# A change to a kernel

A Trainium2 kernel in Tile for eight cores. Each change is traced through the code before it is run; then its result is given, and at the end why.

## The inputs

From the reference program:

~~~python
D_MODEL = 1024
BATCH = 1
SEQ = 1024
DEPTH = 1
CTX_LEN = 256
GRID_W = 64
EPS = 1e-6
SSD_EXPAND = 2
D_INNER = SSD_EXPAND * D_MODEL
HEAD_DIM = 64
N_HEADS = D_INNER // HEAD_DIM
N_GROUPS = 8
HEADS_PER_GROUP = N_HEADS // N_GROUPS
D_STATE = 128
D_CONV = 5
CHUNK = 128
DT_MIN = 1e-3
DT_MAX = 1e-1
GS = N_GROUPS * D_STATE
CONV_DIM = D_INNER + 2 * GS
FFT_WIDTH = D_MODEL
FFT_GROUPS = 8
FFT_GROUP_DIM = FFT_WIDTH // FFT_GROUPS
N_BRANCH = 2
DT_START = CONV_DIM
Z_START = DT_START + 2 * N_HEADS
FFT_START = Z_START + D_INNER
GATE_START = FFT_START + FFT_WIDTH
IN_WIDTH = GATE_START + N_BRANCH * D_MODEL
SSD_IN_WIDTH = Z_START
D_FF = 256 * ((8 * D_MODEL + 3 * 256 - 1) // (3 * 256))
kernel_name = 'hybrid_ssd_fourier_dit_block'
_first_inputs = setup_float32
_narrow_inputs = setup_float32
~~~

The reference program's inputs, by name, type and shape, before any split over the cores:

~~~text
x: bfloat16 [1, 1024, 1024]
c: bfloat16 [1, 1024]
ctx: bfloat16 [1, 256, 1024]
c_ctx: bfloat16 [1024]
w_ada: bfloat16 [1, 1024, 6144]
b_ada: bfloat16 [1, 6144]
norm1_g: bfloat16 [1, 1024]
w_in: bfloat16 [1, 1024, 9280]
conv_w: bfloat16 [1, 5, 4096]
conv_b: bfloat16 [1, 4096]
dt_bias: bfloat16 [1, 2, 32]
a_log: bfloat16 [1, 2, 32]
d_skip: bfloat16 [1, 32]
ssd_norm_g: bfloat16 [1, 2048]
w_ssd_out: bfloat16 [1, 2048, 1024]
w_fft_out: bfloat16 [1, 1024, 1024]
w_o: bfloat16 [1, 1024, 1024]
norm2_g: bfloat16 [1, 1024]
w_ffn_in: bfloat16 [1, 1024, 5632]
w_ffn_out: bfloat16 [1, 2816, 1024]
final_g: bfloat16 [1024]
~~~

## The kernel

This version passes the check below.

~~~python
import math
from contextlib import ExitStack
import ml_dtypes
import numpy as np
import concourse.bass as bass
from concourse import mybir
from concourse.libnrt import PhysicalAddress, get_dma_mask_from_physical, logical_to_physical_core_id
F32 = mybir.dt.float32
BF = mybir.dt.bfloat16
ACT = mybir.ActivationFunctionType
ALU = mybir.AluOpType
EPS = 1e-6
ALL8 = ("core_a", "core_b", "hbm")
GROUPS = [list(range(8))]
def input_shard_spec():
    return {
        "dt_bias": (None, None, ALL8),
        "a_log": (None, None, ALL8),
        "d_skip": (None, ALL8),
        "ssd_norm_g": (None, ALL8),
    }
def _constants():
    i = np.arange(128)
    eye = np.eye(128)
    uf = (i[:, None] > i[None, :]).astype(float)
    ub = (i[:, None] < i[None, :]).astype(float)
    vf = (i[:, None] <= i[None, :]).astype(float)
    vb = (i[:, None] >= i[None, :]).astype(float)
    ones = np.ones((128, 128))
    def dft(n):
        j = np.arange(n)
        return np.exp(-2j * np.pi * np.outer(j, j) / n) / math.sqrt(n)
    r = np.kron(dft(16), np.eye(8))
    c = dft(128)
    w = np.kron(np.eye(2), dft(64))
    negf, negb = -1e30 * (1 - vf), -1e30 * (1 - vb)
    cols = [eye, uf, ub, vf, vb, ones, r.real, r.imag, c.real, c.imag, -c.imag, c.real, w.real, -w.imag, negf, negb]
    return np.concatenate(cols, axis=1).astype(ml_dtypes.bfloat16)
def kernel(tc, ins, outs):
    nc = tc.nc
    V, S, G, PE, SY = nc.vector, nc.scalar, nc.gpsimd, nc.tensor, nc.sync
    pid = nc.partition_id()
    const_np = _constants()
    cdram = nc.inline_tensor(const_np, name="k_consts")
    KB = 1024
    def dep(later, earlier, sync=True):
        cls = mybir.DependencyClass.Sync if sync else mybir.DependencyClass.NoSync
        tc.add_manual_dep(later.ins, earlier.ins.name, mybir.DependencyInfo(cls, mybir.DependencyReason.DATA), reason="order")
    with ExitStack() as st:
        P = st.enter_context(tc.sbuf_pool(name="persist", bufs=1))
        A = st.enter_context(tc.sbuf_pool(name="arena", bufs=1))
        pm = st.enter_context(tc.psum_pool(name="pm", bufs=2))
        pf = st.enter_context(tc.psum_pool(name="pf", bufs=2))
        pt = st.enter_context(tc.psum_pool(name="pt", bufs=2))
        py = st.enter_context(tc.psum_pool(name="py", bufs=2))
        def mm(name):
            return pm.tile([128, 512], F32, tag="mm", name=name)
        def fil(name):
            return pf.tile([128, 512], F32, tag="fil", name=name)
        def yb(name):
            return py.tile([128, 512], F32, tag="y", name=name)
        def tp(name, shape=(128, 1024), dt=BF):
            return pt.tile(list(shape), dt, tag="tp", name=name)
        def at(shape, dt, name, off, bufs=1):
            return A.tile(list(shape), dt, name=name, offset=off, bufs=bufs)
        crow = P.tile([16, 128], BF, name="crow")
        nrow = P.tile([8, 128], BF, name="nrow")
        bada = P.tile([2, 256], BF, name="bada")
        SY.dma_start(out=crow[0:8, :], in_=ins["c"][0, :].rearrange("(k p) -> k p", p=128))
        S.dma_start(out=crow[8:16, :], in_=ins["c_ctx"][:].rearrange("(k p) -> k p", p=128))
        K = P.tile([128, const_np.shape[1]], BF, name="K")
        SY.dma_start(out=K[:, 0:128], in_=cdram[:, 0:128])
        wa1 = at([128, 8, 256], BF, "wa1", 52 * KB)
        SY.dma_start(out=wa1[:], in_=ins["w_ada"][0, :, bass.ds(pid * 256, 256)].rearrange("(k p) n -> p k n", p=128))
        S.dma_start(out=bada[:, 0:256], in_=ins["b_ada"][0, bass.ds(pid * 256, 256)].partition_broadcast(2))
        S.dma_start(out=nrow[:], in_=ins["norm1_g"][0, :].rearrange("(k p) -> k p", p=128))
        xt = at([128, 10, 1024], BF, "xt", 0)
        def xload(b):
            src = ins["x"][0, 256 * b : 256 * b + 256, :] if b < 4 else ins["ctx"][0]
            return SY.dma_start(out=xt[:, 2 * b : 2 * b + 2, :], in_=src.rearrange("(b p) d -> p b d", p=128))
        xload(0)
        xload(1)
        w1 = at([128, 8, 512], BF, "w1", 94 * KB)
        wz = at([128, 8, 256], BF, "wz", 118 * KB)
        wf = at([128, 8, 128], BF, "wf", 122 * KB)
        wdt_all = at([128, 8, 64], BF, "wdt_all", 60 * KB)
        wdt = at([128, 8, 8], BF, "wdt", 61 * KB)
        def win(dst, c0, n):
            return SY.dma_start(out=dst, in_=ins["w_in"][0, :, c0 if isinstance(c0, slice) else bass.ds(c0, n)]
                                .rearrange("(k p) n -> p k n", p=128))
        prow = P.tile([24, 128], BF, name="prow")
        cw = ins["conv_w"][0]
        cb = ins["conv_b"][0]
        G.dma_start(out=prow[0:5, :], in_=cw[:, bass.ds(pid * 256, 128)])
        G.dma_start(out=prow[5:10, :], in_=cw[:, bass.ds(pid * 256 + 128, 128)])
        G.dma_start(out=prow[10:15, :], in_=cw[:, bass.ds(pid * 128 + 2048, 128)])
        G.dma_start(out=prow[15:20, :], in_=cw[:, bass.ds(pid * 128 + 3072, 128)])
        G.dma_start(out=prow[20:22, :], in_=cb[bass.ds(pid * 256, 256)].rearrange("(b c) -> b c", b=2))
        G.dma_start(out=prow[22:23, :], in_=cb[bass.ds(pid * 128 + 2048, 128)].unsqueeze(0))
        G.dma_start(out=prow[23:24, :], in_=cb[bass.ds(pid * 128 + 3072, 128)].unsqueeze(0))
        dtb = P.tile([128, 8], BF, name="dtb")
        G.dma_start(out=dtb[:], in_=ins["dt_bias"][0].rearrange("d j -> (d j)").partition_broadcast(128))
        alog = P.tile([128, 8], BF, name="alog")
        G.dma_start(out=alog[:], in_=ins["a_log"][0].rearrange("d j -> (d j)").partition_broadcast(128))
        ident = K[:, 0:128]
        idf = P.tile([128, 128], F32, name="idf")
        V.tensor_copy(idf[:], ident)
        epst = P.tile([128, 1], F32, name="epst")
        V.memset(epst[:], EPS)
        mhalf = P.tile([128, 10], F32, name="mhalf")
        V.memset(mhalf[:], -0.5)
        scr = P.tile([16, 128], BF, name="scr")
        S.activation(scr[:], crow[:], ACT.Silu)
        psc = tp("psc", (128, 24))
        PE.transpose(psc[:, 0:16], scr[:], ident[0:16, 0:16])
        scT = P.tile([128, 2, 8], BF, name="scT")
        V.tensor_copy(scT[:].rearrange("p v k -> p (v k)"), psc[:, 0:16])
        modT = P.tile([128, 16, 2], F32, name="modT")
        def modulation(wa, n, c0, rows, blk0, ps, late):
            mrow = P.tile([2, n], F32, name=f"mrow{c0}")
            for k in range(8):
                PE.matmul(ps[0:2, 0:n], scT[:, :, k], wa[:, k, :], start=k == 0, stop=k == 7)
            last = V.tensor_tensor(mrow[:], ps[0:2, 0:n], bada[:, c0 : c0 + n], ALU.add)
            with tc.collective(replica_groups=GROUPS, shared_outs=[rows[:]], sems=1) as cc:
                inc = cc.remote_dma_broadcast_einops(rows[:], mrow[:], remote_sem=cc.sems[0], repeat="R p f -> S p R f")
                cc.wait_inc(cc.sems[0], inc, acquire=[rows[:]])
            rv = rows[:].rearrange("v r (b p) -> v (r b) p", p=128)
            nb = n // 16
            pmod = (fil if late else tp)("pmod")
            pmod = pmod[:, 0 : 2 * nb].rearrange("p (b v) -> p b v", v=2) if late else pmod[:].bitcast(F32)[:, 0 : 2 * nb].rearrange("p (b v) -> p b v", v=2)
            for b in range(nb):
                PE.transpose(pmod[:, b, :], rv[:, b, :], idf[0:2, 0:2])
            V.tensor_copy(modT[:, blk0 : blk0 + nb, :], pmod)
            return last
        rows1 = at([2, 8, 256], F32, "rows1", 44 * KB)
        m1 = modulation(wa1, 256, 0, rows1, 0, mm("ada1"), False)
        pn1 = tp("pn1", (128, 8))
        PE.transpose(pn1[:], nrow[:], ident[0:8, 0:8])
        n1g = P.tile([128, 8], F32, name="n1g")
        V.tensor_copy(n1g[:], pn1[:])
        sc1 = P.tile([128, 8, 2], F32, name="sc1")
        V.scalar_tensor_tensor(sc1[:], modT[:, 8:16, :], 1.0, n1g[:].unsqueeze(2).to_broadcast([128, 8, 2]), ALU.add, ALU.mult)
        after_m1 = win(w1[:, :, 256:384], pid * 128 + 2048, 128)
        dep(after_m1, m1)
        wa2 = at([128, 8, 512], BF, "wa2", 36 * KB)
        seq = [after_m1, win(w1[:, :, 384:512], pid * 128 + 3072, 128), win(w1[:, :, 0:256], pid * 256, 256), xload(2), xload(3), xload(4),
               win(wdt_all[:], slice(4096, 4160), 64),
               SY.dma_start(out=K[:, 128:], in_=cdram[:, 128:]),
               SY.dma_start(out=wa2[:], in_=ins["w_ada"][0, :, bass.ds(pid * 512 + 2048, 512)].rearrange("(k p) n -> p k n", p=128))]
        for e0, e1 in zip(seq[:-1], seq[1:]):
            dep(e1, e0, sync=False)
        wg = [None] * 4
        for i in (2, 3, 0, 1):
            t = at([128, 8, 512], BF, f"wg{i}", (62 + 8 * i) * KB)
            dep(SY.dma_start(out=t[:], in_=ins["w_in"][0, :, 7232 + 512 * i : 7744 + 512 * i].rearrange("(k p) n -> p k n", p=128)), seq[-1], sync=False)
            wg[i] = t
        win(wz[:], pid * 256 + 4160, 256)
        win(wf[:], pid * 128 + 6208, 128)
        xown = P.tile([128, 1024], BF, name="xown")
        SY.dma_start(out=xown[:], in_=ins["x"][0, bass.ds(pid * 128, 128), :])
        fg = P.tile([128, 1024], BF, name="fg")
        SY.dma_start(out=fg[:], in_=ins["final_g"][:].partition_broadcast(128))
        UF, UB, VF, VB, ONES = (K[:, 128 * i : 128 * i + 128] for i in range(1, 6))
        R16, C1, C2 = K[:, 768:1024], K[:, 1024:1280], K[:, 1280:1536]
        WR, WN = K[:, 1536:1664], K[:, 1664:1792]
        NEG = (K[:, 1792:1920], K[:, 1920:2048])
        VD = (VF, VB)
        hT = at([128, 8, 1280], BF, "hT", 124 * KB)
        junk = at([128, 1024], BF, "junk", 56 * KB)
        junk2 = at([128, 1024], BF, "junk2", 58 * KB)
        ss = P.tile([128, 10], F32, name="ss")
        rstd = P.tile([128, 10], F32, name="rstd")
        upad = at([128, 4, 1288], BF, "upad", 102 * KB)
        SEG = ((0, 512, 2), (512, 512, 514), (1024, 256, 1030))
        for b in range(4):
            for z0, z1 in ((0, 2), (1026, 1030), (1286, 1288)):
                V.memset(upad[:, b, z0:z1], 0.0)
        pdt = fil("pdt")
        pows = []
        hev = []
        NORM = ((0, 4, 0, 0), (4, 4, 512, 0), (8, 2, 1024, 1))
        for gi, (b0, nb, t0, vec) in enumerate(NORM):
            for b in range(b0, b0 + nb):
                if b % 2:
                    st_ = S.activation(junk[:], xt[:, b, :], ACT.Square, accum_out=ss[:, b : b + 1])
                else:
                    st_ = V.tensor_tensor_reduce(junk2[:], xt[:, b, :], xt[:, b, :], 1.0, 0.0, ALU.mult, ALU.add, ss[:, b : b + 1])
                if b == 0:
                    dep(st_, m1, sync=False)
                if gi > 0:
                    dep(st_, hev[-8 + 2 + 2 * ((b - b0) // 2) + b % 2], sync=False)
            sl = slice(b0, b0 + nb)
            V.tensor_scalar(ss[:, sl], ss[:, sl], 1.0 / 1024, EPS, ALU.mult, ALU.add)
            pows.append(G.tensor_tensor(rstd[:, sl], ss[:, sl], mhalf[:, 0:nb], ALU.pow))
            for b in range(b0, b0 + nb):
                V.tensor_scalar(xt[:, b, :], xt[:, b, :], rstd[:, b : b + 1], None, ALU.mult)
            for k in range(8):
                ps = tp("xT", (128, 512))
                for b in range(nb):
                    PE.transpose(ps[:, 128 * b : 128 * b + 128], xt[:, b0 + b, 128 * k : 128 * k + 128], ident)
                o = hT[:, k, t0 : t0 + 128 * nb]
                if k % 2:
                    hev.append(S.activation(o, ps[:, 0 : 128 * nb], ACT.Identity, bias=modT[:, k, vec : vec + 1], scale=sc1[:, k, vec : vec + 1]))
                else:
                    hev.append(V.tensor_scalar(o, ps[:, 0 : 128 * nb], sc1[:, k, vec : vec + 1], modT[:, k, vec : vec + 1], ALU.mult, ALU.add))
        def project(gi):
            t0, n, u0 = SEG[gi]
            for b in (2, 3, 0, 1):
                ps = mm("u")
                for k in range(8):
                    PE.matmul(ps[:, 0:n], w1[:, k, 128 * b : 128 * b + 128], hT[:, k, t0 : t0 + n], start=k == 0, stop=k == 7)
                if b % 2 or gi:
                    S.copy(upad[:, b, u0 : u0 + n], ps[:, 0:n])
                else:
                    V.tensor_copy(upad[:, b, u0 : u0 + n], ps[:, 0:n])
        project(0)
        prow2 = P.tile([42, 128], BF, name="prow2")
        dsk = P.tile([2, 2], BF, name="dsk")
        for o, i in ((prow2[0:8, :], ins["norm2_g"][0, :].rearrange("(k p) -> k p", p=128)),
                     (prow2[8:10, :], ins["ssd_norm_g"][0, :].rearrange("(k p) -> k p", p=128)),
                     (prow2[10:42, :], ins["b_ada"][0, 2048:6144].rearrange("(b c) -> b c", b=32)),
                     (dsk[:], ins["d_skip"][0, :].rearrange("(b j) -> b j", b=2))):
            dep(G.dma_start(out=o, in_=i), pows[-1], sync=False)
        ppar = tp("ppar", (128, 64))
        PE.transpose(ppar[:, 0:24], prow[:], ident[0:24, 0:24])
        par = P.tile([128, 24], F32, name="par")
        dep(V.tensor_copy(par[:], ppar[:, 0:24]), hev[-1], sync=False)
        cwt, cbt = par[:, 0:20], par[:, 20:24]
        xbc = at([128, 4, 1280], BF, "xbc", 144 * KB)
        CSEG = ((0, 510, 2), (510, 514, 512), (1024, 256, 1030))
        held = []
        def conv_vec(eng, b, gi):
            t0, n, u0 = CSEG[gi]
            acc = A.tile([128, 514], F32, name="acc", tag=f"acc{b}", offset=20 * KB, bufs=3)
            for i in range(5):
                src = upad[:, b, u0 - 2 + i : u0 - 2 + i + n]
                w = cwt[:, 5 * b + i : 5 * b + i + 1]
                if i == 0:
                    eng.tensor_scalar(acc[:, 0:n], src, w, None, ALU.mult)
                else:
                    eng.scalar_tensor_tensor(acc[:, 0:n], src, w, acc[:, 0:n], ALU.mult, ALU.add)
            held.append((b, t0, n, acc))
        diag = at([128, 15, 128], BF, "diag", 113 * KB)
        for i in range(15):
            V.tensor_scalar(diag[:, i, :], ident, cwt[:, i + 5 * (i // 10) : i + 5 * (i // 10) + 1], None, ALU.mult)
        V.tensor_copy(wdt[:].rearrange("p k (d j) -> p k d j", d=2),
                      wdt_all[:].rearrange("p k (d h) -> p k d h", d=2)[:, :, :, bass.ds(pid * 4, 4)])
        for b in range(10):
            for k in range(8):
                PE.matmul(pdt[:, 8 * b : 8 * b + 8], hT[:, k, 128 * b : 128 * b + 128], wdt[:, k, :], start=k == 0, stop=k == 7)
        raw = P.tile([128, 10, 8], F32, name="raw")
        V.tensor_tensor(raw[:], pdt[:, 0:80].rearrange("p (c e) -> p c e", e=8), dtb[:].unsqueeze(1).to_broadcast([128, 10, 8]), ALU.add)
        pre = S.preload_act_table_set("natural_log_exp_and_others")
        dep(pre, hev[-1], sync=False)
        ab = P.tile([128, 10, 8], F32, name="ab")
        i0 = S.activation(ab[:], raw[:], ACT.Abs)
        dep(i0, pre, sync=False)
        S.activation(ab[:], ab[:], ACT.Exp, scale=-1.0)
        S.activation(ab[:], ab[:], ACT.Ln, bias=1.0)
        dt = P.tile([128, 10, 8], F32, name="dt")
        V.scalar_tensor_tensor(dt[:], raw[:], 0.0, ab[:], ALU.max, ALU.add)
        aneg = P.tile([128, 8], F32, name="aneg")
        i1 = S.activation(aneg[:], alog[:], ACT.Exp)
        dep(i1, i0, sync=False)
        a = P.tile([128, 10, 8], F32, name="a")
        V.scalar_tensor_tensor(a[:], dt[:], -1.0, aneg[:].unsqueeze(1).to_broadcast([128, 10, 8]), ALU.mult, ALU.mult)
        abf = P.tile([128, 10, 8], BF, name="abf")
        V.tensor_copy(abf[:], a[:])
        pdec = tp("pdec", (128, 2, 10, 8), F32)
        PE.matmul(pdec[:, 0, :, 0:4], UF, abf[:, :, 0:4], start=True, stop=True)
        PE.matmul(pdec[:, 0, :, 4:8], UB, abf[:, :, 4:8], start=True, stop=True)
        PE.matmul(pdec[:, 1, :, 0:4], ONES, abf[:, :, 0:4], start=True, stop=True)
        for k in range(10):
            PE.matmul(pdec[:, 1, k, 4:8], ONES, abf[:, 7 - k if k < 8 else k, 4:8], start=True, stop=True)
        dec = P.tile([128, 2, 10, 8], F32, name="dec")
        dexp = S.activation(dec[:], pdec[:, 0:2], ACT.Exp)
        wS = P.tile([128, 10, 8], F32, name="wS")
        wsi = V.tensor_tensor(wS[:], dt[:], dec[:, 0], ALU.mult)
        V.tensor_tensor(wS[:, 8, 0:4], wS[:, 8, 0:4], dec[:, 1, 9, 0:4], ALU.mult)
        V.tensor_tensor(wS[:, 9, 4:8], wS[:, 9, 4:8], dec[:, 1, 8, 4:8], ALU.mult)
        wSb = P.tile([128, 10, 8], BF, name="wSb")
        V.tensor_copy(wSb[:], wS[:])
        decb = P.tile([128, 8, 8], BF, name="decb")
        V.tensor_copy(decb[:], dec[:, 1, 0:8])
        dtb16 = P.tile([128, 8, 8], BF, name="dtb16")
        V.tensor_copy(dtb16[:], dt[:, 0:8])
        for gi in range(3):
            if gi:
                project(gi)
            conv_vec(V, 2, gi)
        def decayed(c):
            av = A.tile([128, 8, 128], BF, name="av", tag="av", offset=58 * KB, bufs=2)
            for d in range(2):
                G.tensor_tensor(av[:, 4 * d : 4 * d + 4, :], VD[d].unsqueeze(1).to_broadcast([128, 4, 128]),
                                abf[:, c, 4 * d : 4 * d + 4].unsqueeze(2).to_broadcast([128, 4, 128]), ALU.mult)
            return av
        avs = [decayed(0), decayed(1)]
        drow = P.tile([2, 2, 64], BF, name="drow")
        dep(V.tensor_copy(drow[:], dsk[:].unsqueeze(2).to_broadcast([2, 2, 64])), wsi, sync=False)
        ppar2 = pf.tile([128, 64], BF, tag="fil", name="ppar2")
        PE.transpose(ppar2[:, 0:42], prow2[:], ident[0:42, 0:42])
        PE.transpose(ppar2[:, 42:44], drow[:].rearrange("b j p -> b (j p)"), ident[0:2, 0:2])
        par2 = P.tile([128, 44], F32, name="par2")
        V.tensor_copy(par2[:], ppar2[:, 0:44])
        n2g, gain, badaT, dskip = par2[:, 0:8], par2[:, 8:10], par2[:, 10:42], par2[:, 42:44]
        ddiag = P.tile([128, 2, 128], BF, name="ddiag")
        for b in range(2):
            V.tensor_scalar(ddiag[:, b, :], ident, dskip[:, b : b + 1], None, ALU.mult)
        pa2 = mm("ada2")
        for b in range(4):
            for k in range(8):
                PE.matmul(pa2[:, b : b + 1], wa2[:, k, 128 * b : 128 * b + 128], scT[:, 0, k : k + 1], start=k == 0, stop=k == 7)
        m2 = P.tile([128, 4], F32, name="m2")
        V.tensor_copy(m2[:], pa2[:, 0:4])
        mod2 = P.tile([128, 8, 4], F32, name="mod2")
        with tc.collective(replica_groups=GROUPS, shared_outs=[mod2[:]], sems=1) as cc:
            inc = cc.remote_dma_broadcast_einops(mod2[:], m2[:], remote_sem=cc.sems[0], repeat="R p f -> S p R f")
            cc.wait_inc(cc.sems[0], inc, acquire=[mod2[:]])
        silus = []
        for b, t0, n, acc in held:
            silus.append(S.activation(xbc[:, b, t0 : t0 + n], acc[:, 0:n], ACT.Silu, bias=cbt[:, b : b + 1]))
            dep(silus[-1], dexp, sync=False)
        def conv_pe(b, g):
            for t0, n, u0 in (SEG[2], SEG[0], SEG[1]):
                ps = mm("cv")
                for i in range(5):
                    PE.matmul(ps[:, 0:n], diag[:, 5 * g + i, :], upad[:, b, u0 - 2 + i : u0 - 2 + i + n], start=i == 0, stop=i == 4)
                silus.append(S.activation(xbc[:, b, t0 : t0 + n], ps[:, 0:n], ACT.Silu, bias=cbt[:, b : b + 1]))
                dep(silus[-1], dexp, sync=False)
        conv_pe(0, 0)
        conv_pe(1, 1)
        def wload(dst, src, n):
            for k in range(0, n, 2):
                SY.dma_start(out=dst[:, k : k + 2, :], in_=src[128 * k : 128 * (k + 2), :].rearrange("(k p) n -> p k n", p=128))
        wfo = at([128, 8, 1024], BF, "wfo", 0)
        wload(wfo, ins["w_fft_out"][0], 8)
        xtk = at([128, 8, 4, 64], BF, "xtk", 16 * KB)
        ent = at([128, 8, 2, 4, 64], BF, "ent", 36 * KB)
        btk, xws = {}, {}
        def tokens(c):
            ps = tp("tok", (128, 384))
            for b in range(3):
                PE.transpose(ps[:, 128 * b : 128 * b + 128], xbc[:, b, 128 * c : 128 * c + 128], ident)
            btk[c] = P.tile([128, 128], BF, name="btk", tag="btk", bufs=10)
            V.tensor_copy(btk[c][:], ps[:, 256:384])
            if c < 8:
                xk = xtk[:, c]
            else:
                xk = P.tile([128, 4, 64], BF, name="xkc", tag="xkc", bufs=2)[:]
            S.copy(xk.rearrange("p j d -> p (j d)"), ps[:, 0:256])
            xws[c] = A.tile([128, 8, 64], BF, name="xw", offset=44 * KB, bufs=10)
            V.tensor_tensor(xws[c][:].rearrange("p (d j) e -> p d j e", d=2), xk.unsqueeze(1).to_broadcast([128, 2, 4, 64]),
                            wSb[:, c, :].rearrange("p (d j) -> p d j", d=2).unsqueeze(3).to_broadcast([128, 2, 4, 64]), ALU.mult)
        def step(i):
            ps = yb("st")
            for d in range(2):
                o = ps[:, 256 * d : 256 * d + 256]
                if i == 0:
                    for w in range(2):
                        PE.matmul(o, btk[8 + w][:], xws[8 + w][:, 4 * d : 4 * d + 4, :], start=w == 0, stop=w == 1)
                else:
                    c = 8 - i if d else i - 1
                    PE.matmul(o, btk[c][:], xws[c][:, 4 * d : 4 * d + 4, :], start=True, stop=True)
            new = ent[:, i].rearrange("p d j e -> p (d j e)")
            if i == 0:
                V.tensor_copy(new, ps[:])
            else:
                old = A.tile([128, 8, 64], BF, name="old", bufs=2, offset=54 * KB)
                V.tensor_tensor(old[:], ent[:, i - 1].rearrange("p d j e -> p (d j) e"), decb[:, i - 1, :].unsqueeze(2).to_broadcast([128, 8, 64]), ALU.mult)
                V.tensor_tensor(new, old[:].rearrange("p a e -> p (a e)"), ps[:], ALU.add)
        for c in (9, 8, 0, 7, 1, 6, 2, 5, 3, 4):
            tokens(c)
        conv_pe(3, 2)
        for i in range(8):
            step(i)
        mods = P.tile([128, 32], F32, name="mods")
        V.tensor_tensor(mods[:], mod2[:].rearrange("p r f -> p (r f)"), badaT, ALU.add)
        g1h = P.tile([128, 8], F32, name="g1h")
        V.tensor_scalar(g1h[:], mods[:, 0:8], 0.5, None, ALU.mult)
        sc2 = P.tile([128, 8], F32, name="sc2")
        V.scalar_tensor_tensor(sc2[:], mods[:, 16:24], 1.0, n2g, ALU.add, ALU.mult)
        hown = P.tile([128, 8, 128], BF, name="hown")
        V.tensor_copy(hown[:], hT[:, :, bass.ds(pid * 128, 128)])
        th = P.tile([128, 16, 128], BF, name="th")
        pre0 = S.preload_act_table_set("exp_and_others")
        dep(pre0, silus[-1], sync=False)
        gtanh, ylast = [], []
        def gates(i, pool):
            ps = pool("g")
            for q in range(4):
                for k in range(8):
                    g_ = PE.matmul(ps[:, 128 * q : 128 * q + 128], wg[i][:, k, 128 * q : 128 * q + 128], hown[:, k, :], start=k == 0, stop=k == 7)
                    if i < 2 and q == k == 0:
                        dep(g_, ylast[-1], sync=False)
            gtanh.append(S.activation(th[:, 4 * i : 4 * i + 4, :].rearrange("p a t -> p (a t)"), ps[:], ACT.Tanh, scale=0.5))
            dep(gtanh[-1], pre0, sync=False)
        gates(2, fil)
        gates(3, fil)
        pxo = pf.tile([128, 1024], BF, tag="fil", name="pxo")
        for k in range(8):
            PE.transpose(pxo[:, 128 * k : 128 * k + 128], xown[:, 128 * k : 128 * k + 128], ident)
        xoT = P.tile([128, 8, 128], BF, name="xoT")
        S.copy(xoT[:].rearrange("p k t -> p (k t)"), pxo[:])
        wso = [at([128, 8, 1024], BF, "wso0", 20 * KB), at([128, 8, 1024], BF, "wso1", 78 * KB)]
        wload(wso[0], ins["w_ssd_out"][0], 8)
        wload(wso[1], ins["w_ssd_out"][0, 1024:2048, :], 8)
        ysend = P.tile([128, 8, 2, 128], BF, name="ysend")
        yrecv = P.tile([128, 8, 2, 128], BF, name="yrecv")
        zs = P.tile([128, 2, 1024], BF, name="zs")
        V.tensor_scalar(gain, gain, 0.5, None, ALU.mult)
        exps = []
        Ms, eas, xdts = {}, {}, {}
        def stage1(c):
            tk = slice(128 * c, 128 * c + 128)
            av = avs[c] if c < 2 else decayed(c)
            pd = mm("pd")
            for d in range(2):
                PE.matmul(pd[:], (UF, UB)[d], av[:, 4 * d : 4 * d + 4, :], start=d == 0, stop=d == 1)
            E = at([128, 4, 128], BF, "E", 94 * KB, 3)
            exps.append(S.activation(E[:].rearrange("p j l -> p (j l)"), pd[:], ACT.Exp))
            dep(exps[-1], pre0, sync=False)
            pe = mm("pe")
            for jl in range(2):
                PE.matmul(pe[64 * jl : 64 * jl + 64, :], ONES[:, 0:64], av[:].rearrange("p (g jl) l -> p jl g l", jl=2)[:, jl], start=True, stop=True)
            xdts[c] = at([128, 2, 4, 64], BF, "xdt", 97 * KB, 3)
            G.tensor_tensor(xdts[c][:], xtk[:, c].unsqueeze(1).to_broadcast([128, 2, 4, 64]),
                            dtb16[:, c, :].rearrange("p (d j) -> p d j", d=2).unsqueeze(3).to_broadcast([128, 2, 4, 64]), ALU.mult)
            eas[c] = at([128, 512], BF, "ea", 104 * KB, 3)
            exps.append(S.activation(eas[c][:], pe[:], ACT.Exp))
            dep(exps[-1], pre0, sync=False)
            pc = tp("pc", (128, 128), F32)
            PE.matmul(pc[:], xbc[:, 2, tk], xbc[:, 3, tk], start=True, stop=True)
            cbm = at([128, 2, 128], BF, "cbm", 116 * KB, 2)
            V.tensor_tensor(cbm[:], pc[:].unsqueeze(1).to_broadcast([128, 2, 128]), K[:, 384:640].rearrange("p (d l) -> p d l", d=2), ALU.mult)
            Ms[c] = at([128, 2, 4, 128], BF, "M", 100 * KB, 2)
            V.tensor_tensor(Ms[c][:], E[:].unsqueeze(1).to_broadcast([128, 2, 4, 128]), cbm[:].unsqueeze(2).to_broadcast([128, 2, 4, 128]), ALU.mult)
        def stage2(c, yp):
            tk = slice(128 * c, 128 * c + 128)
            yo = tp("yo", (128, 512), F32)
            for d in range(2):
                for b in range(2):
                    PE.matmul(yo[:, 256 * d + 128 * b : 256 * d + 128 * b + 128], ent[:, 7 - c if d else c, d, 2 * b : 2 * b + 2, :].rearrange("p j e -> p (j e)"),
                              xbc[:, 3, tk], start=True, stop=True)
            tm = at([128, 2, 2, 128], BF, "tm", 107 * KB, 2)
            V.tensor_tensor(tm[:].rearrange("p d a l -> p (d a l)"), yo[:], eas[c][:], ALU.mult)
            with tc.manual_schedule(engines={mybir.EngineType.PE}):
                for b in range(2):
                    o = yp[:, 256 * b + 128 * (c % 2) : 256 * b + 128 * (c % 2) + 128]
                    PE.matmul(o, ddiag[:, b, :], xbc[:, b, tk], start=True, stop=False)
                    for d in range(2):
                        PE.matmul(o, ident, tm[:, d, b, :], start=False, stop=False)
                    for d in range(2):
                        for jl in range(2):
                            e = 2 * b + jl
                            ylast.append(PE.matmul(o[64 * jl : 64 * jl + 64, :], xdts[c][:, d, e, :], Ms[c][:, d, e, :], start=False, stop=d == 1))
        half = {}
        def epilogue_a(q, yp):
            y2 = at([128, 512], F32, "y2", 109 * KB, 2)
            V.tensor_tensor(y2[:].rearrange("p (b t) -> p b t", b=2), yp[:].rearrange("p (b t) -> p b t", b=2),
                            zs[:, :, 256 * q : 256 * q + 256], ALU.mult)
            sq = at([128, 512], BF, "sq", 113 * KB, 2)
            S.activation(sq[:], y2[:], ACT.Square)
            pss = tp("pss", (128, 2), F32)
            for w in range(2):
                for b in range(2):
                    PE.matmul(pss[:, w : w + 1], sq[:, 256 * b + 128 * w : 256 * b + 128 * w + 128], ONES[:, 0:1], start=b == 0, stop=b == 1)
            ms = P.tile([128, 2], F32, name="ms", bufs=2)
            V.tensor_scalar(ms[:], pss[:], 1.0 / 1024, EPS, ALU.mult, ALU.add)
            G.tensor_tensor(ms[:], ms[:], mhalf[:, 0:2], ALU.pow)
            half[q] = y2, ms
        def epilogue_b(q):
            y2, ms = half[q]
            rh = P.tile([128, 2, 2], BF, name="rh", bufs=2)
            V.tensor_copy(rh[:, 0], ms[:])
            V.tensor_tensor(rh[:, 1], ms[:], rh[:, 0], ALU.subtract)
            pb = tp("pb", (128, 256), F32)
            for w in range(2):
                for i in range(2):
                    PE.matmul(pb[:, 128 * w : 128 * w + 128], rh[:, i, w : w + 1].to_broadcast([128, 128]), ident, start=i == 0, stop=i == 1)
            for b in range(2):
                V.scalar_tensor_tensor(ysend[:, 2 * q : 2 * q + 2, b, :], y2[:, 256 * b : 256 * b + 256].rearrange("p (c l) -> p c l", l=128),
                                       gain[:, b : b + 1], pb[:].rearrange("p (c l) -> p c l", l=128), ALU.mult, ALU.mult)
        ftm = at([128, 8, 128], BF, "ftm", 52 * KB)
        fg_t = at([128, 2, 16, 64], BF, "fg_t", 54 * KB)
        fh = at([128, 8, 256], BF, "fh", 44 * KB)
        fsend = P.tile([128, 8, 128], BF, name="fsend")
        frecv = P.tile([128, 8, 128], BF, name="frecv")
        hv = hT[:, :, 0:1024].rearrange("p k (i o) -> p k o i", o=8)
        def zunit(t0, b):
            ps = fil("z")
            for k in range(8):
                PE.matmul(ps[:], wz[:, k, 128 * b : 128 * b + 128], hT[:, k, t0 : t0 + 512], start=k == 0, stop=k == 7)
            zt = at([128, 512], BF, "zt", 48 * KB, 2)
            dep(S.activation(zt[:], ps[:], ACT.Tanh, scale=0.5), pre0, sync=False)
            return V.scalar_tensor_tensor(zs[:, b, t0 : t0 + 512], zt[:], 1.0, ps[:], ALU.add, ALU.mult)
        def f0(g2):
            ps = fil("f")
            for w in range(4):
                for k in range(8):
                    PE.matmul(ps[:, 128 * w : 128 * w + 128], hv[:, k, 4 * g2 + w, :], wf[:, k, :], start=k == 0, stop=k == 7)
            V.tensor_copy(ftm[:, 4 * g2 : 4 * g2 + 4, :].rearrange("p a c -> p (a c)"), ps[:])
        def f1(q):
            ps = fil("f1")
            for w in range(2):
                PE.matmul(ps[:, 256 * w : 256 * w + 256], ftm[:, 2 * q + w, :], R16, start=True, stop=True)
            V.tensor_copy(fg_t[:].rearrange("p c r (w o) -> p o (c r) w", o=8)[:, 2 * q : 2 * q + 2],
                   ps[:].rearrange("p (o r w) -> p o r w", o=2, w=8))
        def f2(q):
            fgv = fg_t[:].rearrange("p c r w -> p c (r w)")
            ps = fil("f2")
            for w in range(2):
                kb = 2 * q + w
                PE.matmul(ps[:, 256 * w : 256 * w + 256], fgv[:, 0, 128 * kb : 128 * kb + 128], C1, start=True, stop=False)
                PE.matmul(ps[:, 256 * w : 256 * w + 256], fgv[:, 1, 128 * kb : 128 * kb + 128], C2, start=False, stop=True)
            S.copy(fh[:, 2 * q : 2 * q + 2, :].rearrange("p a c -> p (a c)"), ps[:])
        def f3(q):
            ps = fil("f3")
            for w in range(4):
                kb = 4 * q + w
                PE.matmul(ps[:, 128 * w : 128 * w + 128], fh[:, kb, 0:128], WR, start=True, stop=False)
                PE.matmul(ps[:, 128 * w : 128 * w + 128], fh[:, kb, 128:256], WN, start=False, stop=True)
            S.copy(fsend[:, 4 * q : 4 * q + 4, :].rearrange("p a c -> p (a c)"), ps[:])
        def fexchange():
            with tc.collective(replica_groups=GROUPS, shared_outs=[frecv[:]], sems=1) as cc:
                inc = cc.remote_dma_broadcast_einops(frecv[:], fsend[:], remote_sem=cc.sems[0], rearrange="R p S f -> S p R f")
                cc.wait_inc(cc.sems[0], inc, acquire=[frecv[:]])
        fillers = {
            0: lambda: (zunit(0, 0), f0(0)),
            1: lambda: (zunit(0, 1), f0(1)),
            2: lambda: [f1(q) for q in range(4)],
            3: lambda: [f2(q) for q in range(4)],
            4: lambda: ([f3(q) for q in range(2)], zunit(512, 0), fexchange()),
            5: lambda: zunit(512, 1),
        }
        stage1(0)
        stage1(1)
        for c in range(8):
            q = c // 2
            if c < 6:
                stage1(c + 2)
            if c % 2 == 0:
                yp = yb("yp")
            stage2(c, yp)
            if c in fillers:
                fillers[c]()
            if c % 2:
                epilogue_a(q, yp)
            elif q:
                epilogue_b(q - 1)
        epilogue_b(3)
        with tc.collective(replica_groups=GROUPS, shared_outs=[yrecv[:]], sems=1) as cc:
            inc = cc.remote_dma_broadcast_einops(yrecv[:].rearrange("p r b f -> p r (b f)"), ysend[:].rearrange("p r b f -> p r (b f)"),
                                                 remote_sem=cc.sems[0], rearrange="R p S f -> S p R f")
            cc.wait_inc(cc.sems[0], inc, acquire=[yrecv[:]])
        wo = at([128, 8, 1024], BF, "wo", 124 * KB)
        wload(wo, ins["w_o"][0], 8)
        mg = at([128, 8, 128], F32, "mg", 54 * KB)
        mT = at([128, 8, 128], BF, "mT", 52 * KB)
        for h in range(2):
            ps = mm("pf")
            for q in range(4):
                for k in range(8):
                    f_ = PE.matmul(ps[:, 128 * q : 128 * q + 128], wfo[:, k, 512 * h + 128 * q : 512 * h + 128 * q + 128], frecv[:, k, :], start=k == 0, stop=k == 7)
                    if q == k == 0:
                        dep(f_, ylast[-1], sync=False)
            V.scalar_tensor_tensor(mg[:, 4 * h : 4 * h + 4, :].rearrange("p k t -> p (k t)"),
                                   th[:, 8 + 4 * h : 12 + 4 * h, :].rearrange("p k t -> p (k t)"), 1.0, ps[:], ALU.add, ALU.mult)
        gates(0, fil)
        gates(1, fil)
        tmp = at([128, 512], F32, "tmp", 60 * KB)
        first_merge = None
        for h in range(2):
            ps = mm("ps")
            for q in range(4):
                for k in range(16):
                    m_ = PE.matmul(ps[:, 128 * q : 128 * q + 128], wso[k // 8][:, k % 8, 512 * h + 128 * q : 512 * h + 128 * q + 128], yrecv[:, k // 2, k % 2, :], start=k == 0, stop=k == 15)
                    first_merge = first_merge or m_
                n = 4 * h + q
                V.scalar_tensor_tensor(tmp[:, 128 * q : 128 * q + 128], th[:, n, :], 1.0, ps[:, 128 * q : 128 * q + 128], ALU.add, ALU.mult)
                V.tensor_tensor(mT[:, n, :], tmp[:, 128 * q : 128 * q + 128], mg[:, n, :], ALU.add)
        chunks = [(512 * i, min(512, 2816 - 512 * i)) for i in range(6)]
        spots = [44, 62, 70, 36, 0, 8, 94, 102, 20, 110, 118, 140]
        wff = {}
        for i in range(6):
            c0, n = chunks[i]
            for kind in range(2):
                t = at([128, 8, n], BF, f"wfi{i}_{kind}", spots[2 * i + kind] * KB)
                for hh in range(2):
                    dm = SY.dma_start(out=t[:, 4 * hh : 4 * hh + 4, :],
                                      in_=ins["w_ffn_in"][0, 512 * hh : 512 * hh + 512, 2816 * kind + c0 : 2816 * kind + c0 + n].rearrange("(k p) n -> p k n", p=128))
                    if 2 * i + kind >= 1:
                        dep(dm, first_merge)
                wff[kind, i] = t
        xnT = at([128, 8, 128], F32, "xnT", 16 * KB)
        sq2 = at([128, 8, 128], BF, "sq2", 58 * KB)
        pn = tp("pn", (128, 128), F32)
        pre2 = S.preload_act_table_set("natural_log_exp_and_others")
        dep(pre2, gtanh[-1], sync=False)
        for h in range(2):
            ps = mm("po")
            for q in range(4):
                n = 4 * h + q
                for k in range(8):
                    PE.matmul(ps[:, 128 * q : 128 * q + 128], wo[:, k, 128 * n : 128 * n + 128], mT[:, k, :], start=k == 0, stop=k == 7)
                V.scalar_tensor_tensor(xnT[:, n, :], ps[:, 128 * q : 128 * q + 128], g1h[:, n : n + 1], xoT[:, n, :], ALU.mult, ALU.add)
                dep(S.activation(sq2[:, n, :], xnT[:, n, :], ACT.Square), pre2, sync=False)
        for n in range(8):
            PE.matmul(pn[:], ONES, sq2[:, n, :], start=n == 0, stop=n == 7)
        rs2 = P.tile([128, 128], F32, name="rs2")
        S.activation(rs2[:], pn[:], ACT.Ln, scale=1.0 / 1024, bias=epst[:])
        rexp = S.activation(rs2[:], rs2[:], ACT.Exp, scale=-0.5)
        h2 = at([128, 8, 128], BF, "h2", 54 * KB)
        for n in range(8):
            V.scalar_tensor_tensor(h2[:, n, :], xnT[:, n, :], sc2[:, n : n + 1], rs2[:], ALU.mult, ALU.mult)
            if n % 2:
                V.tensor_scalar(h2[:, n, :], h2[:, n, :], mods[:, 8 + n : 9 + n], None, ALU.add)
            else:
                last_h2 = S.activation(h2[:, n, :], h2[:, n, :], ACT.Identity, bias=mods[:, 8 + n : 9 + n])
        pre3 = S.preload_act_table_set("silu_and_others")
        dep(pre3, last_h2, sync=False)
        aT = at([128, 22, 128], BF, "aT", 144 * KB)
        wfoo = []
        for i, o in enumerate((78, 124, 44, 62)):
            t = at([128, 22, 256], BF, f"wfoo{i}", o * KB)
            for hh in range(2):
                SY.dma_start(out=t[:, 11 * hh : 11 * hh + 11, :],
                             in_=ins["w_ffn_out"][0, 1408 * hh : 1408 * hh + 1408, 256 * i : 256 * i + 256].rearrange("(k p) n -> p k n", p=128))
            wfoo.append(t)
        for i in range(6):
            c0, n = chunks[i]
            pgu = []
            for kind in range(2):
                ps = mm("pg")
                for q in range(n // 128):
                    for k in range(8):
                        PE.matmul(ps[:, 128 * q : 128 * q + 128], wff[kind, i][:, k, 128 * q : 128 * q + 128], h2[:, k, :], start=k == 0, stop=k == 7)
                pgu.append(ps)
            sg = P.tile([128, 512], BF, name="sg", bufs=2)
            last_silu = S.activation(sg[:, 0:n], pgu[0][:, 0:n], ACT.Silu)
            V.tensor_tensor(aT[:, 4 * i : 4 * i + n // 128, :].rearrange("p k t -> p (k t)"), pgu[1][:, 0:n], sg[:, 0:n], ALU.mult)
        orecv = [at([128, 7, 256], BF, f"orecv{h}", 4 * h * KB) for h in range(4)]
        for h in range(4):
            V.memset(orecv[h][:], 0.0)
        xo = at([128, 8, 128], F32, "xo", 150 * KB)
        sq3 = P.tile([128, 8, 128], BF, name="sq3")
        pre4 = S.preload_act_table_set("natural_log_exp_and_others")
        dep(pre4, last_silu, sync=False)
        pt3 = [yb("pt3"), yb("pt3")]
        p3 = fil("p3")
        for n in range(8):
            ps = mm("pof")
            for k in range(22):
                PE.matmul(ps[:, 0:128], wfoo[n // 2][:, k, 128 * (n % 2) : 128 * (n % 2) + 128], aT[:, k, :], start=k == 0, stop=k == 21)
            V.scalar_tensor_tensor(xo[:, n, :], ps[:, 0:128], mods[:, 24 + n : 25 + n], xnT[:, n, :], ALU.mult, ALU.add)
            dep(S.activation(sq3[:, n, :], xo[:, n, :], ACT.Square), pre4, sync=False)
            PE.transpose(pt3[n // 4][:, 128 * (n % 4) : 128 * (n % 4) + 128], xo[:, n, :], idf[:])
            PE.matmul(p3[:, 0:1], sq3[:, n, :], ONES[:, 0:1], start=n == 0, stop=n == 7)
            if n == 3:
                xf = at([128, 512], F32, "xf", 36 * KB)
                V.tensor_tensor(xf[:], pt3[0][:], fg[:, 0:512], ALU.mult)
        r3 = P.tile([128, 1], F32, name="r3")
        S.activation(r3[:], p3[:, 0:1], ACT.Ln, scale=1.0 / 1024, bias=epst[:])
        S.activation(r3[:], r3[:], ACT.Exp, scale=-0.5)
        ob = at([128, 1024], BF, "ob", 60 * KB)
        for h in range(2):
            hs = slice(256 * h, 256 * h + 256)
            S.activation(ob[:, 512 * h : 512 * h + 256], xf[:, 256 * h : 256 * h + 256], ACT.Copy, scale=r3[:])
            V.scalar_tensor_tensor(ob[:, 512 * h + 256 : 512 * h + 512], pt3[1][:, 256 * h : 256 * h + 256], r3[:], fg[:, 512 + 256 * h : 768 + 256 * h], ALU.mult, ALU.mult)
        COL = (0, 512, 256, 768)
        for h in range(4):
            SY.dma_start(out=outs[0][0][0:128, COL[h] : COL[h] + 256], in_=ob[:, 256 * h : 256 * h + 256])
        def phys(r, arm):
            return logical_to_physical_core_id(arm.logical - arm.logical % 8 + r, arm.node_id_4, trn_type="TRN2")
        with tc.collective(replica_groups=GROUPS, shared_outs=[o[:] for o in orecv], sems=4) as cc:
            for arm in tc.SwitchCoreId([mybir.EngineType.Pool], n=256):
                dst = phys(0, arm)
                pa = PhysicalAddress.from_phys(dst)
                mask = get_dma_mask_from_physical(arm.pa.phys, dst)
                inc = sum(bin(get_dma_mask_from_physical(phys(r, arm), dst)).count("1") for r in range(1, 8))
                r = arm.logical % 8
                if r == 0:
                    cc.wait_entry_barrier(synchronizes=[o[:] for o in orecv])
                    for h in range(4):
                        cc.wait_inc(cc.sems[h], inc, acquire=[orecv[h][:]])
                else:
                    for h in range(4):
                        cc.remote_dma(orecv[h][:, r - 1, :], ob[:, 256 * h : 256 * h + 256], remote_sem=cc.sems[h], pid=pa.pnc, routing_id=pa.rid, dma_engine_mask=mask)
        for h in range(4):
            SY.dma_start(out=outs[0][0][128:, COL[h] : COL[h] + 256].rearrange("(r p) f -> p r f", p=128), in_=orecv[h][:])
~~~

## The check

Each version is built for the chip and then run in the instruction-level simulator with its race detector on. The run must end, and the outputs must be finite and agree with the reference within bounds. A version can fail by a data race, a semaphore race, a deadlock, NaN or inf, wrong values, a read of memory that it has not written, or a refusal by the build. The simulator fills memory that was never written with NaN and refuses most reads of bytes that still belong to an earlier tile. Tile gives a tile its slot at its first write; tiles of one tag take their slots in the order in which the code first writes them, while other ready work may be reordered; a deadlock over slots is found when the kernel is built.

## Change 1, to the kernel above

~~~diff
--- before.py
+++ after.py
@@ -280,8 +280,9 @@
         V.tensor_tensor(wS[:, 9, 4:8], wS[:, 9, 4:8], dec[:, 1, 8, 4:8], ALU.mult)
         wSb = P.tile([128, 10, 8], BF, name="wSb")
         V.tensor_copy(wSb[:], wS[:])
-        decb = P.tile([128, 8, 8], BF, name="decb")
-        V.tensor_copy(decb[:], dec[:, 1, 0:8])
+        decb = at([128, 7, 8, 64], BF, "decb", 28 * KB)
+        for k in range(7):
+            G.tensor_copy(decb[:, k], dec[:, 1, k, :].unsqueeze(2).to_broadcast([128, 8, 64]))
         dtb16 = P.tile([128, 8, 8], BF, name="dtb16")
         V.tensor_copy(dtb16[:], dt[:, 0:8])
         for gi in range(3):
@@ -349,7 +350,7 @@
                 xk = P.tile([128, 4, 64], BF, name="xkc", tag="xkc", bufs=2)[:]
             S.copy(xk.rearrange("p j d -> p (j d)"), ps[:, 0:256])
             xws[c] = A.tile([128, 8, 64], BF, name="xw", offset=44 * KB, bufs=10)
-            V.tensor_tensor(xws[c][:].rearrange("p (d j) e -> p d j e", d=2), xk.unsqueeze(1).to_broadcast([128, 2, 4, 64]),
+            (G if c in (8, 7, 6, 4) else V).tensor_tensor(xws[c][:].rearrange("p (d j) e -> p d j e", d=2), xk.unsqueeze(1).to_broadcast([128, 2, 4, 64]),
                             wSb[:, c, :].rearrange("p (d j) -> p d j", d=2).unsqueeze(3).to_broadcast([128, 2, 4, 64]), ALU.mult)
         def step(i):
             ps = yb("st")
@@ -366,7 +367,7 @@
                 V.tensor_copy(new, ps[:])
             else:
                 old = A.tile([128, 8, 64], BF, name="old", bufs=2, offset=54 * KB)
-                V.tensor_tensor(old[:], ent[:, i - 1].rearrange("p d j e -> p (d j) e"), decb[:, i - 1, :].unsqueeze(2).to_broadcast([128, 8, 64]), ALU.mult)
+                V.tensor_tensor(old[:], ent[:, i - 1].rearrange("p d j e -> p (d j) e"), decb[:, i - 1], ALU.mult)
                 V.tensor_tensor(new, old[:].rearrange("p a e -> p (a e)"), ps[:], ALU.add)
         for c in (9, 8, 0, 7, 1, 6, 2, 5, 3, 4):
             tokens(c)
@@ -425,14 +426,14 @@
             xdts[c] = at([128, 2, 4, 64], BF, "xdt", 97 * KB, 3)
             G.tensor_tensor(xdts[c][:], xtk[:, c].unsqueeze(1).to_broadcast([128, 2, 4, 64]),
                             dtb16[:, c, :].rearrange("p (d j) -> p d j", d=2).unsqueeze(3).to_broadcast([128, 2, 4, 64]), ALU.mult)
-            eas[c] = at([128, 512], BF, "ea", 104 * KB, 3)
+            eas[c] = at([128, 512], BF, "ea", 108 * KB, 3)
             exps.append(S.activation(eas[c][:], pe[:], ACT.Exp))
             dep(exps[-1], pre0, sync=False)
             pc = tp("pc", (128, 128), F32)
             PE.matmul(pc[:], xbc[:, 2, tk], xbc[:, 3, tk], start=True, stop=True)
             cbm = at([128, 2, 128], BF, "cbm", 116 * KB, 2)
             V.tensor_tensor(cbm[:], pc[:].unsqueeze(1).to_broadcast([128, 2, 128]), K[:, 384:640].rearrange("p (d l) -> p d l", d=2), ALU.mult)
-            Ms[c] = at([128, 2, 4, 128], BF, "M", 100 * KB, 2)
+            Ms[c] = at([128, 2, 4, 128], BF, "M", 100 * KB, 4)
             V.tensor_tensor(Ms[c][:], E[:].unsqueeze(1).to_broadcast([128, 2, 4, 128]), cbm[:].unsqueeze(2).to_broadcast([128, 2, 4, 128]), ALU.mult)
         def stage2(c, yp):
             tk = slice(128 * c, 128 * c + 128)
@@ -441,11 +442,11 @@
                 for b in range(2):
                     PE.matmul(yo[:, 256 * d + 128 * b : 256 * d + 128 * b + 128], ent[:, 7 - c if d else c, d, 2 * b : 2 * b + 2, :].rearrange("p j e -> p (j e)"),
                               xbc[:, 3, tk], start=True, stop=True)
-            tm = at([128, 2, 2, 128], BF, "tm", 107 * KB, 2)
+            tm = at([128, 2, 2, 128], BF, "tm", 111 * KB, 2)
             V.tensor_tensor(tm[:].rearrange("p d a l -> p (d a l)"), yo[:], eas[c][:], ALU.mult)
             with tc.manual_schedule(engines={mybir.EngineType.PE}):
                 for b in range(2):
-                    o = yp[:, 256 * b + 128 * (c % 2) : 256 * b + 128 * (c % 2) + 128]
+                    o = yp[:, 128 * b : 128 * b + 128]
                     PE.matmul(o, ddiag[:, b, :], xbc[:, b, tk], start=True, stop=False)
                     for d in range(2):
                         PE.matmul(o, ident, tm[:, d, b, :], start=False, stop=False)
@@ -454,32 +455,21 @@
                             e = 2 * b + jl
                             ylast.append(PE.matmul(o[64 * jl : 64 * jl + 64, :], xdts[c][:, d, e, :], Ms[c][:, d, e, :], start=False, stop=d == 1))
         half = {}
-        def epilogue_a(q, yp):
-            y2 = at([128, 512], F32, "y2", 109 * KB, 2)
-            V.tensor_tensor(y2[:].rearrange("p (b t) -> p b t", b=2), yp[:].rearrange("p (b t) -> p b t", b=2),
-                            zs[:, :, 256 * q : 256 * q + 256], ALU.mult)
-            sq = at([128, 512], BF, "sq", 113 * KB, 2)
+        def epilogue_a(c, yp):
+            y2 = at([128, 2, 128], F32, "y2", 113 * KB, 2)
+            V.tensor_tensor(y2[:], yp[:, 0:256].rearrange("p (b t) -> p b t", b=2), zs[:, :, 128 * c : 128 * c + 128], ALU.mult)
+            sq = at([128, 2, 128], BF, "sq", 115 * KB, 2)
             S.activation(sq[:], y2[:], ACT.Square)
-            pss = tp("pss", (128, 2), F32)
-            for w in range(2):
-                for b in range(2):
-                    PE.matmul(pss[:, w : w + 1], sq[:, 256 * b + 128 * w : 256 * b + 128 * w + 128], ONES[:, 0:1], start=b == 0, stop=b == 1)
-            ms = P.tile([128, 2], F32, name="ms", bufs=2)
-            V.tensor_scalar(ms[:], pss[:], 1.0 / 1024, EPS, ALU.mult, ALU.add)
-            G.tensor_tensor(ms[:], ms[:], mhalf[:, 0:2], ALU.pow)
-            half[q] = y2, ms
-        def epilogue_b(q):
-            y2, ms = half[q]
-            rh = P.tile([128, 2, 2], BF, name="rh", bufs=2)
-            V.tensor_copy(rh[:, 0], ms[:])
-            V.tensor_tensor(rh[:, 1], ms[:], rh[:, 0], ALU.subtract)
-            pb = tp("pb", (128, 256), F32)
-            for w in range(2):
-                for i in range(2):
-                    PE.matmul(pb[:, 128 * w : 128 * w + 128], rh[:, i, w : w + 1].to_broadcast([128, 128]), ident, start=i == 0, stop=i == 1)
             for b in range(2):
-                V.scalar_tensor_tensor(ysend[:, 2 * q : 2 * q + 2, b, :], y2[:, 256 * b : 256 * b + 256].rearrange("p (c l) -> p c l", l=128),
-                                       gain[:, b : b + 1], pb[:].rearrange("p (c l) -> p c l", l=128), ALU.mult, ALU.mult)
+                PE.matmul(yp[:, 256:384], ONES, sq[:, b, :], start=b == 0, stop=b == 1)
+            rb = at([128, 128], F32, "rb", 117 * KB, 2)
+            V.tensor_scalar(rb[:], yp[:, 256:384], 1.0 / 1024, EPS, ALU.mult, ALU.add)
+            G.tensor_tensor(rb[:], rb[:], mhalf[:, 0:1].to_broadcast([128, 128]), ALU.pow)
+            half[c] = y2, rb
+        def epilogue_b(c):
+            y2, rb = half[c]
+            for b in range(2):
+                V.scalar_tensor_tensor(ysend[:, c, b, :], y2[:, b, :], gain[:, b : b + 1], rb[:], ALU.mult, ALU.mult)
         ftm = at([128, 8, 128], BF, "ftm", 52 * KB)
         fg_t = at([128, 2, 16, 64], BF, "fg_t", 54 * KB)
         fh = at([128, 8, 256], BF, "fh", 44 * KB)
@@ -498,12 +488,12 @@
             for w in range(4):
                 for k in range(8):
                     PE.matmul(ps[:, 128 * w : 128 * w + 128], hv[:, k, 4 * g2 + w, :], wf[:, k, :], start=k == 0, stop=k == 7)
-            V.tensor_copy(ftm[:, 4 * g2 : 4 * g2 + 4, :].rearrange("p a c -> p (a c)"), ps[:])
+            S.copy(ftm[:, 4 * g2 : 4 * g2 + 4, :].rearrange("p a c -> p (a c)"), ps[:])
         def f1(q):
             ps = fil("f1")
             for w in range(2):
                 PE.matmul(ps[:, 256 * w : 256 * w + 256], ftm[:, 2 * q + w, :], R16, start=True, stop=True)
-            V.tensor_copy(fg_t[:].rearrange("p c r (w o) -> p o (c r) w", o=8)[:, 2 * q : 2 * q + 2],
+            S.copy(fg_t[:].rearrange("p c r (w o) -> p o (c r) w", o=8)[:, 2 * q : 2 * q + 2],
                    ps[:].rearrange("p (o r w) -> p o r w", o=2, w=8))
         def f2(q):
             fgv = fg_t[:].rearrange("p c r w -> p c (r w)")
@@ -525,29 +515,25 @@
                 inc = cc.remote_dma_broadcast_einops(frecv[:], fsend[:], remote_sem=cc.sems[0], rearrange="R p S f -> S p R f")
                 cc.wait_inc(cc.sems[0], inc, acquire=[frecv[:]])
         fillers = {
-            0: lambda: (zunit(0, 0), f0(0)),
-            1: lambda: (zunit(0, 1), f0(1)),
+            0: lambda: (zunit(0, 0), zunit(0, 1)),
+            1: lambda: (f0(0), f0(1)),
             2: lambda: [f1(q) for q in range(4)],
-            3: lambda: [f2(q) for q in range(4)],
-            4: lambda: ([f3(q) for q in range(2)], zunit(512, 0), fexchange()),
-            5: lambda: zunit(512, 1),
+            3: lambda: ([f2(q) for q in range(4)], zunit(512, 0), zunit(512, 1)),
+            4: lambda: ([f3(q) for q in range(2)], fexchange()),
         }
         stage1(0)
         stage1(1)
         for c in range(8):
-            q = c // 2
             if c < 6:
                 stage1(c + 2)
-            if c % 2 == 0:
-                yp = yb("yp")
+            yp = yb("yp")
             stage2(c, yp)
             if c in fillers:
                 fillers[c]()
-            if c % 2:
-                epilogue_a(q, yp)
-            elif q:
-                epilogue_b(q - 1)
-        epilogue_b(3)
+            epilogue_a(c, yp)
+            if c:
+                epilogue_b(c - 1)
+        epilogue_b(7)
         with tc.collective(replica_groups=GROUPS, shared_outs=[yrecv[:]], sems=1) as cc:
             inc = cc.remote_dma_broadcast_einops(yrecv[:].rearrange("p r b f -> p r (b f)"), ysend[:].rearrange("p r b f -> p r (b f)"),
                                                  remote_sem=cc.sems[0], rearrange="R p S f -> S p R f")
~~~

### Trace

1. Hunks in order.
 - `decb`: P tile [128,8,8] becomes an arena tile [128,7,8,64] BF at 28 KB, filled by seven G copies.
 - `tokens`: the `xws` multiply goes to G for c in (8,7,6,4).
 - `step`: reads `decb[:, i - 1]` with no broadcast.
 - `stage1`: `ea` moves to 108 KB; `M` gets 4 slots.
 - `stage2`: `tm` moves to 111 KB; `o` becomes `yp[:, 128*b : 128*b+128]`.
 - Epilogue: per chunk; the sum of squares goes into `yp[:, 256:384]`; new `rb` at 117 KB; `pss`, `pb`, `ms`, `rh` go.
 - `f0`, `f1`: evacuation moves from V to S.
 - Fillers regrouped; the loop takes one `yp` per chunk.

2. Size of `decb`: 7·8·64·2 = 7168 B, so 28..35 KB. Earlier tiles near it: `xt` 10·1024·2 = 20480 B at 0..20 KB; `acc` 3 slots of 2056 B from 20 KB, ending near 26.1 KB; `wa2` from 36 KB; `ent` 36..44 KB. None touches 28..35. The later tile there is `wso0`, 16 KB at 20..36. Its `wload` is written after all `step(i)` calls, so `decb`'s readers come earlier in the code.

3. Can that overlap make a slot cycle? `wso0` waits for the release of `decb`, whose last reader is step 7 on V. Step 7 needs `btk`, `xws`, `ent` and `decb`. `ent` waits for `wa2`, read by the `pa2` matmuls. None of these needs a DMA behind `wso0` on SY; the DMAs after it on that queue are `wso1`, later weights and the output stores. The reverse order, `wso0` taking its bytes before `decb`'s first write, would be a cycle. However, `wso0`'s DMAs are written behind `wfo`'s on the same queue, and `wfo` (0..16 KB) needs `xt` released; `decb` is written far earlier in the code. Nothing printed puts `wso0` first. A small doubt stays with the scheduler.

4. Indices of `decb`: `step` uses i = 1..7, so rows 0..6; the loop `for k in range(7)` writes exactly those. Row k holds `dec[:, 1, k, :]` spread over 64, the value of the old broadcast, cast to BF as before. `dec` is not rewritten after `dexp`: the `wS` corrections only read it. G reads and writes SBUF only, which it may. Every copy and its reader on V cross engines through tracked tiles.

5. `xws` on G: operands are `xk` (SBUF, `xtk` or `xkc`), `wSb` (SBUF) and `xws[c]` (SBUF), shape [128,2,4,64]. The `xdt` product already has this form with the same broadcasts. Is the Q7 stale-read warning met, that consecutive Pool instructions are no barrier between cores? All operands sit on the same partitions as the output, and the inputs come from S and V, so no core reads another core's writes. There are ten tiles for ten slots, hence no reuse, and mixing writers cannot jam a slot.

6. Arena map in the chunk loop.
 - `E` 3·1024: 94..97. `xdt` 3·1024: 97..100.
 - `M` 4·2048: 100..108. `ea` 3·1024: 108..111.
 - `tm` 2·1024: 111..113. `y2` 2·(2·128·4 = 1024): 113..115.
 - `sq` 2·512: 115..116. `cbm` 2·512: 116..117. `rb` 2·512: 117..118.
 - `wz` from 118.
Each range ends where the next begins. The older tiles beneath, `w1` (94..102), `upad` (102 to about 112.1) and `diag` (113..116.75), have their last readers in `project` and `conv_pe`, all before `stage1(0)`. Later `wff` tiles (94..118) are written after the epilogues.

7. Slot lifetimes. `ea`, `xdt`: `stage1(c + 2)` precedes `stage2(c)`, so c, c+1, c+2 live: three. `M` needs three and has four. `y2`, `rb`: `epilogue_a(0)`, then `epilogue_a(1)`, `epilogue_b(0)`, then `epilogue_a(2)`: two live, two slots. In the middle, `epilogue_a(5)` follows `epilogue_b(3)`. At the end `epilogue_b(7)` stands after the loop and finds `half[7]`.

8. `yp` slots: tag "y", two banks. `yp(2)` needs `yp(0)` released; its last access is the V read of `yp[:, 256:384]` in `epilogue_a(0)`, written before `stage2(2)`. The ONES matmul of chunk 0 sits on PE outside the `manual_schedule` block and earlier in the code, so nothing in chunk 2's block is needed for it. The `st` tiles end before and `pt3` comes after.

9. Written bits inside one `yp` bank. b=0: `start=True` at columns 0:128, two ident matmuls, four half-partition matmuls. Then b=1 with `start=True` at 128:256 clears the whole bank's bits, but group b=0 has finished; the manual schedule fixes this order on PE. The Trainium skill (PSUM page) says that `first_mm` clears bits, not data, so columns 0:128 stay readable. The ONES group at 256:384 starts when `sq` is ready; `sq` needs `y2`, which needs all of `yp[:, 0:256]`. Its b=0 clears and overwrites, b=1 adds. No other open group shares the bank.

10. Could V and PE hit this bank at once? V reads 0:256, S squares the SBUF copy, PE writes 256:384, V reads it: a chain of data dependencies. The next `stage2` writes the other bank. `y2`'s multiply has one PSUM input and one SBUF input.

11. Values. ONES.T @ `sq[:, b, :]` puts the channel sum of token t on every partition, summed over both b: 256 channels. `zs` is z(1+tanh(z/2)), twice silu, so the squares are fourfold and 1/1024 gives the mean over 256. `gain` carries 0.5. `rb` is per token along the free axis, as `pb` was, without the hi/lo split. `mhalf[:, 0:1].to_broadcast([128, 128])` supplies -0.5; `rb`, `mhalf` are fp32 in SBUF, legal on G. `ysend[:, c, b, :]` for c 0..7 is the old `2q:2q+2` pair.

12. `zs` before use: `epilogue_a(0)` reads `zs[:, :, 0:128]`; filler 0 now calls `zunit(0, 0)` and `zunit(0, 1)`. Chunks 0..3 stay below 512. Chunk 4 reads 512..639; filler 3 wrote both 512 halves.

13. FFT order: `f0` both at c=1, `f1` at 2, `f2` at 3, `f3` and `fexchange` at 4. `ftm` (52..54), `fg_t` (54..58), `fh` (44..48), `zt` (48..50) overlie `xw` and `old`, finished in the steps. `hT` is replaced by `wo` only later.

14. S.copy in `f1`: output [128,2,32,8], where (c r) merges since 16·64 = 1024 is c's stride. That is three free dims, PSUM to SBUF, legal on ScalarE; the skill's activation page says copy is in every table set, so no function is missing.

15. Removed blocks carried no manual waits; `ylast` keeps its final entry for the `gates` and `f_` edges. Collective semaphores are untouched.

16. Weighing: no definite fault found. The riskiest new access is `decb` under `wso0`'s bytes, closed by the `wload(wso[0], ...)` line standing after every `step(i)`; the second is the sum in `yp[:, 256:384]`, closed by `start=b == 0` after finished groups. The forecast is a pass, with a slot deadlock as the leading remaining risk.

Verdict before the run: it passes the check (chance of passing: 86 in 100).

### Result

The version passed the check.

## Why change 1 passed

A near version read memory that it had not written, or went out of bounds:

~~~text
concourse.bass_interp.WorkerFailure: Worker process crashed during simulation: 1 (exit code 1), 2 (exit code 1), 3 (exit code 1), 4 (exit code 1), 5 (exit code 1), 6 (exit code 1), 7 (exit code 1), 8 (exit code 1)
Worker 1 raised RuntimeError: Attempt to read data for sbuf tensor zs_1064 (id: 111) accessed memory that's partially uninitialized
(The other workers' errors are in this exception's `raised`, and on stderr.)
~~~

From that version to this one:

~~~diff
--- before.py
+++ after.py
@@ -516,10 +516,9 @@
                 cc.wait_inc(cc.sems[0], inc, acquire=[frecv[:]])
         fillers = {
-            0: lambda: (zunit(0, 0), f0(0)),
-            1: lambda: (zunit(0, 1), f0(1)),
+            0: lambda: (zunit(0, 0), zunit(0, 1)),
+            1: lambda: (f0(0), f0(1)),
             2: lambda: [f1(q) for q in range(4)],
-            3: lambda: [f2(q) for q in range(4)],
-            4: lambda: ([f3(q) for q in range(2)], zunit(512, 0), fexchange()),
-            5: lambda: zunit(512, 1),
+            3: lambda: ([f2(q) for q in range(4)], zunit(512, 0), zunit(512, 1)),
+            4: lambda: ([f3(q) for q in range(2)], fexchange()),
         }
         stage1(0)
~~~

The easiest place to break was `zs`, because the epilogue now runs once per chunk. `epilogue_a(c, yp)` multiplies `yp[:, 0:256]` by `zs[:, :, 128 * c : 128 * c + 128]`, so each call needs both b rows of its columns.

`zunit(t0, b)` writes one b row over 512 tokens. At c = 0 the call reads both rows of columns 0 to 127, and `0: lambda: (zunit(0, 0), zunit(0, 1))` has written both, since `fillers[c]()` stands before `epilogue_a(c, yp)`. At c = 4 it reads columns 512 to 639 of both rows, and filler 3 now ends with `zunit(512, 0), zunit(512, 1)`.

The near version kept the old table, with `zunit(0, 1)` in filler 1 and `zunit(512, 1)` in filler 5. Its c = 0 epilogue therefore read row b = 1 one chunk before the write, and c = 4 would have done the same. The message names `zs_1064` as "partially uninitialized", which fits row 0 written and row 1 not; likely the c = 0 read, as the message does not print the columns.

The old table was safe in the passing kernel because its epilogue ran only at odd c: the first read came at c = 1 and the second half at c = 5. The rule, that unwritten bytes may as a rule not be read, comes from the check and the message.

On a chip. No chip run of this version is shown, and a pass in the simulator leaves that open.

The trace in hindsight. The forecast was right. Step 12 decided it: filler 0 writes both rows before `epilogue_a(0)`, and filler 3 both 512 rows before chunk 4. The near run confirms that this order matters. Step 16 ranks `decb` under `wso0` as "The riskiest new access"; the printed failure was in `zs`, which that step does not mention.

Step 6 holds on a recount: `cbm` has two slots of 2·128·2 = 512 B and ends at 117 KB, `rb` has two of 512 B and ends at 118, and no range overlaps the next. Step 7 is false in "`M` needs three": the kernel above passed with two `M` slots under the same order of `stage1(c + 2)` before `stage2(c)`, so the four slots are more than the check requires; the verdict does not turn on it.

The pass settles the slot doubt left open in step 3.

To carry over. When a consumer is split to run more often and earlier, list for each new call which slices it reads and check that the interleaved producers have written all of them, every row included, by that call.
